# A change to a kernel

A Trainium2 kernel in raw Bass. Each change is traced through the code before it is run; then its result is given, and at the end why.

## The inputs

From the reference program:

~~~python
D_MODEL = 1024
BATCH = 1
SEQ = 512
DEPTH = 2
N_A_LAYERS = DEPTH // 2
N_B_LAYERS = DEPTH - N_A_LAYERS
HEAD_DIM = 64
EPS = 1e-6
ROPE_THETA = 10000.0
MLSTM_HEADS = 4
MLSTM_DV = (3 * D_MODEL // 4) // MLSTM_HEADS
MLSTM_DQK = MLSTM_DV // 2
MLSTM_QK_W = MLSTM_HEADS * MLSTM_DQK
MLSTM_V_W = MLSTM_HEADS * MLSTM_DV
MLSTM_CHUNK = 64
GATE_SOFTCAP = 15.0
M_INIT = -1e30
SWA_Q_HEADS = (3 * D_MODEL // 4) // HEAD_DIM
SWA_KV_HEADS = 4
SWA_Q_W = SWA_Q_HEADS * HEAD_DIM
SWA_KV_W = SWA_KV_HEADS * HEAD_DIM
SWA_WINDOW = 128
MEM_TOKENS = 256
MEM_HEADS = 4
MEM_HEAD_DIM = (D_MODEL // 4) // MEM_HEADS
MEM_W = MEM_HEADS * MEM_HEAD_DIM
A_IN_W = 2 * MLSTM_QK_W + 2 * MLSTM_V_W + 2 * MLSTM_HEADS + MEM_W
B_IN_W = SWA_Q_W + MEM_W
MIX_W = MLSTM_V_W + MEM_W
D_FF = ((8 * D_MODEL // 3 + 255) // 256) * 256
CHUNK = 64
Q_BLOCK = 128
N_MIXERS = 2
HEAD_DIM_2 = 128
N_MEM = 256
MEM_WIDTH = MEM_HEADS * HEAD_DIM_2
MIX_WIDTH = 2 * D_MODEL
CONV_WIDTH = MIX_WIDTH - MEM_WIDTH
def setup_inputs(seed=0):
    out = dict(first_inputs(seed))
    for name, value in second_inputs(seed + 1).items():
        if name != "x":
            out[name + "_2"] = value
    return out
def setup_inputs(seed=0):
    import zlib
    import numpy as np
    out = dict(_drawn_inputs(seed))
    spreads = {}
    factors = {'sinks_b': 6.921,
     'mem_ln_g_2': 7.032,
     'mem_ln_b_2': 8.0,
     'a_conv_b_2': 8.0,
     'a_ln_g_2': 6.067,
     'a_ln_b_2': 8.0,
     'a_post_b_2': 3.908,
     'b_w_mkv_2': 4.938,
     'b_post_b_2': 5.681}
    for name, (base, spread) in spreads.items():
        noise = np.random.default_rng([zlib.crc32(name.encode()), seed]).standard_normal(out[name].shape)
        drawn = base * np.exp(spread * noise) if base else spread * noise
        out[name] = __import__('jax').numpy.asarray(drawn.astype(out[name].dtype))
    for name, factor in factors.items():
        out[name] = (out[name] * factor).astype(out[name].dtype)
    return out
~~~

## The kernel

This version passes the check below. Parts that the changes do not touch are left out, as marked.

~~~python
import math
from contextlib import contextmanager
import numpy as np
import concourse.bass as bass
from concourse import mybir
F32 = mybir.dt.float32
F32R = mybir.dt.float32r
I32 = mybir.dt.int32
ALU = mybir.AluOpType
ACT = mybir.ActivationFunctionType
AX = mybir.AxisListType
ENG = mybir.EngineType
P = 128
D = 1024
KB = D // P
SEQ = 512
NT = SEQ // P
MEMT = 2
MEM = MEMT * P
EPS = 1e-6
LN_EPS = 1e-5
NEG = -1e30
UNIT = 2048
LH, LQK, LV = 4, 96, 192
A_IN = 2 * LH * LQK + 2 * LH * LV + 2 * LH + 256
A_CHUNK = A_IN // 6
COL_V, COL_O = 2 * LH * LQK, 2 * LH * LQK + LH * LV
COL_GATE = COL_O + LH * LV
COL_MQ = COL_GATE + 2 * LH
SOFTCAP = 15.0
SH, SKV, HD = 12, 4, 64
DFF = 2816
FB = DFF // P
CONVW, TAPS = 1536, 31
CB = CONVW // P
AH = 12
IH, IHD = 8, 64
TOPK = SEQ // 4
MIXB = 2048 // P
ALPHA = 4.0 ** 0.25
GC_MEM, GC_LNG, GC_LNB = (0, 8), 16, 24
GC_TAP = 32
GC_CB = GC_TAP + CB * TAPS
GC_CG, GC_CBETA = GC_CB + CB, GC_CB + 2 * CB
N_COLS = GC_CB + 3 * CB
R_MIXPOST, R_FFNPOST = (0, 2048), (1024, 3072)
R_APG, R_APB, R_BPG, R_BPB = 4096, 5120, 6144, 7168
R_MIXPRE, R_FFNPRE, R_KV = (8192, 9216), (10240, 11264), 12288
R_MLSTM = 13312
R_GATE = R_MLSTM + LH * LV
R_SINK = R_GATE + 2 * LH
N_ROWS = R_SINK + SH
K_ID, K_ONE = 0, 128
K_BLOCK = 256
K_TRI, K_SWA, K_CAUS, K_INV = K_BLOCK, K_BLOCK + 128, K_BLOCK + 384, K_BLOCK + 896
K_END_1 = K_INV + 32
K_ADM, K_DIST, K_SLOPE = K_BLOCK, K_BLOCK + 512, K_BLOCK + 1024
N_CONST = K_SLOPE + AH
def alibi_slopes(n):
    p = 2 ** int(math.floor(math.log2(n)))
    return [2.0 ** (-8.0 * (i + 1) / p) for i in range(p)] + \
           [2.0 ** (-4.0 * (2 * i + 1) / p) for i in range(n - p)]
# ... lines 63 to 80 left out
class Signal:
    every = []
    def __init__(self, nc, name):
        self.sem, self.n, self.trip = nc.alloc_semaphore(name), 0, None
        Signal.every.append(self)
    def value(self, more=0):
        n = self.n + more
        return n if self.trip is None else self.trip + n
    def now(self, more=0):
        return self.sem, self.value(more)
    def mark(self, ins, by=1):
        ins.then_inc(self.sem, by)
        return self.expect(by)
    def expect(self, by):
        self.n += by
        return self.now()
@contextmanager
def loop(nc, trips, engines, per_trip):
    before = {s: s.n for s in Signal.every}
    with nc.Fori(0, trips, engines=engines) as i:
        for s, by in per_trip.items():
            s.trip = i * by
        yield i
    real = {s: s.n - before[s] for s in Signal.every if s.n != before[s]}
    assert real == {s: b for s, b in per_trip.items() if b}, {s.sem.name: b for s, b in real.items()}
    for s, by in per_trip.items():
        s.trip, s.n = None, before[s] + trips * by
def weave(*lists):
    at = [((i + 0.5) / len(steps), n, i) for n, steps in enumerate(lists) for i in range(len(steps))]
    for _, n, i in sorted(at):
        lists[n][i]()
def wait(engine, *tokens):
    for sem, value in tokens:
        if isinstance(value, int) and value <= 0:
            continue
        engine.wait_ge(sem, value)
PER_TWO_UNITS = {"split_hi": 2, "split_lo": 2, "unit_used": 2, "raw_even": 16, "raw_odd": 16,
                 "bank0_read": 1, "bank1_read": 1, "bank2_read": 1, "bank3_read": 1}
PER_CONV = {**PER_TWO_UNITS, "group_full": 2, "dve_done": 32}
PER_GATE3 = {**PER_TWO_UNITS, "group_full": 14, "bank4_read": 3, "bank5_read": 3, "bank6_read": 3,
             "bank7_read": 3, "dve_done": 112, "pool_done": 4}
PER_GATE4 = {**PER_TWO_UNITS, "group_full": 50, "bank4_read": 12, "bank5_read": 12, "bank6_read": 12,
             "bank7_read": 12, "act_done": 18, "dve_done": 70, "pool_done": 16}
def build(nc, x_in, mem_in, mem2_in, pos_in, cols_in, rows_in, const_in, weights_in, out):
    pe, act, dve, pool, sp = nc.tensor, nc.scalar, nc.vector, nc.gpsimd, nc.sync
    Signal.every = []
    sig = lambda name: Signal(nc, name)
    loaded = sig("loaded")
    mem_there = [sig("mem_there"), sig("mem2_there")]
    x_there = sig("x_there")
    parked = sig("parked")
    mem_park = nc.dram_tensor("mem_park", (2, P, 2048), F32, kind="Internal").ap()
    stored = sig("stored")
    pooled = sig("pool_loads")
    in_row_a, in_row_b = sig("in_row_a"), sig("in_row_b")
    raw = [sig("raw_even"), sig("raw_odd")]
    hi, lo = sig("split_hi"), sig("split_lo")
    used = sig("unit_used")
    full = sig("group_full")
    free = [sig(f"bank{b}_read") for b in range(8)]
    A, V, G = sig("act_done"), sig("dve_done"), sig("pool_done")
    n_units = weights_in.shape[0]
    at = [16512]
    def place(name, shape, dtype=F32, offset=None):
        size = 4 * int(np.prod(shape[1:]))
        if offset is None:
            offset, at[0] = at[0], at[0] + (size + 31) // 32 * 32
        return nc.alloc_sbuf_tensor_at(name, shape, dtype, offset=offset)
    const = place("const", [P, N_CONST])
    cols = place("cols", [P, N_COLS])
    row_a = place("row_a", [P, D])
    row_b = place("row_b", [P, D])
# ... lines 153 to 161 left out
    XH = place("XH", [P, KB, SEQ], F32R)
    XL = place("XL", [P, KB, SEQ], F32R)
    RAW = [place(f"RAW{j}", [P, UNIT]) for j in range(2)]
    WH = [place(f"WH{j}", [P, UNIT], F32R) for j in range(2)]
    WL = [place(f"WL{j}", [P, UNIT], F32R) for j in range(2)]
    big = at[0]
    BIG = (229344 - big) // 32 * 32
    assert BIG >= 2 * FB * SEQ * 4, BIG
    S_buf = [place(f"S{j}", [P, SEQ], offset=x_base + 2048 * j) for j in range(4)]
    T_buf = [place(f"T{j}", [P, SEQ], offset=x_base + 8192 + 2048 * j) for j in range(4)]
# ... lines 172 to 176 left out
    HH = place("HH", [P, FB, SEQ], F32R, offset=big)
    HL = place("HL", [P, FB, SEQ], F32R, offset=big + FB * SEQ * 4)
# ... lines 179 to 181 left out
    mem_kv1 = [place("mem_kv1_0", [P, 2, 2, 256], offset=big + 41088),
               place("mem_kv1_1", [P, 2, 2, 256], offset=big + 2 * FB * SEQ * 4)]
    assert BIG >= 2 * FB * SEQ * 4 + 4096
    m2_parts = [place(f"m2_{part}", [P, KB, MEM], F32R, offset=big + 16384 + 8192 * j)
                for j, part in enumerate(("high", "low"))]
    mem_kv2 = [place(f"mem_kv2_{l}", [P, 2048], offset=big + 8192 * l) for l in range(2)]
    qkT = place("qkT", [P, 2 * LH, SEQ], offset=big + 45184)
    mixed = place("mixed", [P, NT, D], offset=big + 61568)
    mqT = place("mqT", [P, 2, SEQ], offset=big + 77952)
    q_tok = place("q_tok", [P, NT, D], offset=big)
    kv_tok = place("kv_tok", [P, NT, 2 * SKV * HD], offset=big + 16384)
    kT = place("kT", [P, 2, SEQ], offset=big + 24576)
    kT_swapped = place("kT_swapped", [P, 2, SEQ], offset=big + 28672)
    qT = place("qT", [P, KB, SEQ], offset=big + 45184)
    Y = place("Y", [P, MIXB, SEQ], offset=big)
    gate = place("gate", [P, MIXB, SEQ], offset=big + 32768)
    YH = place("YH", [P, KB, SEQ], F32R, offset=big + 32768)
    misc = big + 65536
    YL = place("YL", [P, KB, SEQ], F32R, offset=misc)
    squared = [place(f"squared{j}", [P, SEQ], offset=misc + 16384 + 2048 * j) for j in range(4)]
    mean = place("mean", [P, SEQ], offset=misc + 24576)[:, :]
    dev = place("dev", [P, SEQ], offset=misc + 26624)[:, :]
    PAD = TAPS - 1
    CH = CB // 2
    conv_in = [place("conv_in_0", [P, CH, SEQ + PAD], offset=big + 32768),
               place("conv_in_1", [P, CH, SEQ + PAD], offset=misc)]
    kv2 = [place("kv2_0", [P, 2048], offset=misc + 13056), place("kv2_1", [P, 2048], offset=misc + 12288)]
    S_mem = [place(f"Sm{j}", [P, MEM], offset=misc + 21248 + 1024 * j) for j in range(4)]
    T_mem = [place(f"Tm{j}", [P, MEM], offset=misc + 25344 + 1024 * j) for j in range(3)]
    assert 65536 + 28416 <= BIG
    row_at = 16512 + 4 * N_CONST // 32 * 32 + 32 * (4 * N_CONST % 32 > 0) + (4 * N_COLS + 31) // 32 * 32
    q_now = [place(f"q_now{j}", [P, P], offset=row_at + 512 * j) for j in range(4)]
    odd_taps = place("odd_taps", [P, SEQ], offset=row_at + 2048)
    dkT = place("dkT", [P, SEQ], offset=misc)
    d_val = place("d_val", [P, NT, P], offset=misc + 2048)
    sel = place("sel", [P, NT, SEQ], offset=misc + 4096)
    qiT = place("qiT", [P, 4, SEQ], offset=misc + 20480)
    wi = place("wi", [P, NT, IH], offset=misc + 28672)
    top8 = place("top8", [P, 8], offset=misc + 28800)
    ranking = [place(f"ranking{j}", [P, SEQ], offset=big + 32768 + 2048 * j) for j in range(2)]
    assert 65536 + 28832 <= BIG
    kiT = place("kiT", [P, SEQ], offset=row_at)
    wiT = place("wiT", [P, SEQ], offset=row_at + 2048)
    dvT = place("dvT", [P, SEQ], offset=row_at + 4096)
    relu = [place(f"relu{j}", [P, SEQ], offset=row_at + 4096 + 2048 * j) for j in range(2)]
    S_dsa = [place(f"Sd{j}", [P, SEQ], offset=o) for j, o in enumerate(
        (misc + 20480, misc + 22528, misc + 24576, row_at + 6144))]
    q_dsa = [place(f"q_dsa{j}", [P, P], offset=misc + 26624 + 512 * j) for j in range(4)]
    T_dsa = [place(f"Td{j}", [P, SEQ], offset=row_at + 2048 * j) for j in range(3)]
    bank = [nc.alloc_psum_tensor(f"bank{b}", [P, SEQ], F32) for b in range(8)]
    ring = [0, 0]
    def product_bank():
        b = ring[0] % 4
        ring[0] += 1
        wait(pe, free[b].now())
        return b
    spare = [4, 4]
    def spare_bank():
        b = spare[0] + ring[1] % spare[1]
        ring[1] += 1
        wait(pe, free[b].now())
        return b
    ident = const[:, K_ID:K_ID + P]
    ones = const[:, K_ONE:K_ONE + P]
    def col(base, k):
        return cols[:, base + k:base + k + 1]
    G.mark(pool.memset(minus_half, -0.5))
    G.mark(pool.memset(rms_eps, EPS))
    wait(pool, G.mark(pool.memset(ln_eps, LN_EPS)))
    pos = place("pos", [P, NT], I32, offset=big + 36864)
    mem_tok = [place(f"mem_tok{m}", [P, MEMT, D], offset=big + 57344 + 8192 * m) for m in range(2)]
    loaded.mark(sp.dma_start(const[:, 0:K_END_1], const_in[:, 0:K_END_1]), 16)
    loaded.mark(sp.dma_start(cols[:, :], cols_in), 16)
    t_loaded = loaded.mark(sp.dma_start(pos[:, :], pos_in), 16)
    t_mem = [there.mark(sp.dma_start(mem_tok[m][:, :, :], src[0].rearrange("(t p) d -> p t d", p=P)), 16)
             for m, (there, src) in enumerate(zip(mem_there, (mem_in, mem2_in)))]
    t_rows = pooled.mark(pool.dma_start(
        small_rows[:, 0:2 * LH + SH],
        rows_in[R_GATE:N_ROWS].rearrange("(a n) -> a n", a=1).partition_broadcast(P)), 16)
    def quiet():
        return [s.now() for s in (A, V, G, full, used, lo, *free)]
    def load_row(dst, start, n=D):
        wait(pool, *quiet())
        src = rows_in[start:start + n].rearrange("(a n) -> a n", a=1).partition_broadcast(P)
        return (in_row_a if dst is row_a else in_row_b).mark(pool.dma_start(dst[:, 0:n], src), 16)
    for j in range(2):
        sp.dma_start(RAW[j][:, :], weights_in[j]).then_inc(raw[j].sem, 16)
# ... lines 269 to 274 left out
    def low_parts_on(engine):
        rest_by[0] = engine
        wait(engine, lo.now())
    def split_next():
        j = hi.n % 2
        if hi.trip is None and hi.n >= n_units:
            return
        wait(act, raw[j].expect(16), used.now())
        t = hi.mark(act.activation(WH[j][:, :], RAW[j][:, :], ACT.Copy))
        wait(rest_by[0], t)
        lo.mark(rest_by[0].tensor_tensor(WL[j][:, :], RAW[j][:, :], WH[j][:, :].bitcast(F32), ALU.subtract))
    def split_pieces():
        state = {}
        def piece(q):
            if q == 0:
                state["slot"] = hi.n % 2
                wait(act, raw[state["slot"]].expect(16), used.now())
            j, s, last = state["slot"], slice(q * UNIT // 4, (q + 1) * UNIT // 4), q == 3
            t = (hi if last else A).mark(act.activation(WH[j][:, s], RAW[j][:, s], ACT.Copy))
            wait(dve, t)
            (lo if last else V).mark(dve.tensor_tensor(WL[j][:, s], RAW[j][:, s], WH[j][:, s].bitcast(F32),
                                                       ALU.subtract))
        return [lambda q=q: piece(q) for q in range(4)]
    def three_passes(ps, ah, al, bh, bl, first, last):
        pe.matmul(ps, ah, bh, start=first, stop=False)
        pe.matmul(ps, ah, bl, start=False, stop=False)
        return pe.matmul(ps, al, bh, start=False, stop=last)
    def unit_steps(n, epilogue, widths=(P, P), first=0, source=(XH, XL), split=True, spread=False):
        state, results, steps = {}, [], []
        def begin():
            state["slot"] = used.n % 2
            wait(pe, (lo.sem, used.value(1)))
        def block(c, w, at, kb):
            if kb == 0:
                state["bank"] = product_bank()
            j, b = state["slot"], state["bank"]
            s = slice(kb * 256 + at, kb * 256 + at + w)
            mm = three_passes(bank[b][0:w, 0:n], WH[j][:, s], WL[j][:, s], source[0][:, kb, first:first + n],
                              source[1][:, kb, first:first + n], kb == 0, kb == KB - 1)
            if kb == KB - 1:
                results.append((b, (used if c == len(widths) - 1 else full).mark(mm)))
        def end():
            epilogue(results)
            if split and not spread:
                split_next()
        at = 0
        steps.append(begin)
        for c, w in enumerate(widths):
            steps += [lambda c=c, w=w, at=at, kb=kb: block(c, w, at, kb) for kb in range(KB)]
            at += w
        if spread:
            for q, piece in enumerate(split_pieces()):
                steps[4 * q + 2] = lambda piece=piece, step=steps[4 * q + 2]: (step(), piece())
        steps.append(end)
        return steps
    def unit_features(n, epilogue, widths=(P, P), first=0):
        for step in unit_steps(n, epilogue, widths, first):
            step()
    def chunk_steps(n, k_blocks, tiles, tokens, epilogue, per_unit=4, first=0, ready=None):
        banks, results = [], []
        def unit(k0, split=True):
            ks = range(k0, min(k0 + per_unit, k_blocks))
            end = ks[-1] == k_blocks - 1
            j = used.n % 2
# ... lines 339 to 361 left out
    def chunk_tokens(*args, **more):
        for step in chunk_steps(*args, **more):
            step()
# ... lines 365 to 367 left out
    def settle():
        dve.tensor_copy(small[:, 204:205], ident[:, 0:1])
    def inverse_root(v, eps):
        t = V.mark(dve.tensor_scalar(v, v, eps, None, ALU.add))
        wait(pool, t)
        t = G.mark(pool.tensor_tensor(v, v, minus_half[:, 0:v.shape[-1]], ALU.pow))
        wait(dve, t)
    def rms_scale(src, tiles, ready, junk=None):
        wait(act, *ready)
        wait(dve, *ready)
# ... lines 378 to 388 left out
        inverse_root(small[:, 0:tiles], EPS)
    def turn_split(src, tiles, ready, g=None, b=None, first=0, target=(XH, XL)):
        n = tiles * P
        wait(pe, *ready)
# ... lines 393 to 416 left out
    def root_on_pool(v, eps, ready):
        wait(pool, *ready)
        wait(pool, G.mark(pool.tensor_tensor(v, v, eps[:, 0:v.shape[-1]], ALU.add)))
        return G.mark(pool.tensor_tensor(v, v, minus_half[:, 0:v.shape[-1]], ALU.pow))
    def turn_tile(src, t, ready):
        wait(pe, *ready)
        banks = []
        for half in range(2):
            k = spare_bank()
            for q in range(4):
                kb = 4 * half + q
                mm = pe.transpose(bank[k][:, q * P:(q + 1) * P], src[:, t, kb * P:(kb + 1) * P], ident)
            banks.append((k, full.mark(mm)))
        return banks
    def parts_of_tile(t, banks):
        for half, (k, token) in enumerate(banks):
            ps = bank[k][:, :].rearrange("p (q n) -> p q n", q=4)
            high = XH[:, 4 * half:4 * half + 4, t * P:(t + 1) * P]
            low = XL[:, 4 * half:4 * half + 4, t * P:(t + 1) * P]
            wait(act, token)
            h = A.mark(act.activation(high, ps, ACT.Copy))
            wait(dve, h)
            free[k].mark(dve.tensor_tensor(low, ps, high.bitcast(F32), ALU.subtract))
    def norm_steps(mix=None, row=None, pre=None, squares=True):
        for e in (act, dve, pool):
            wait(e, *quiet())
        rooted, turned = {}, {}
        def square(t, ready):
            if pre is None or not squares:
                rooted[t] = ready
                return
            wait(act, *ready)
            root = x_root[:, t:t + 1]
            a = A.mark(act.activation(xn[:, t, :], x_res[:, t, :], ACT.Square, scale=1.0 / 32, accum_out=root))
            rooted[t] = [root_on_pool(root, rms_eps, [a])]
# ... lines 452 to 467 left out
        def scale_and_turn(t):
            if pre is None:
                turned[t] = turn_tile(x_res, t, rooted[t])
                return
            wait(dve, pre, *rooted[t])
            v = V.mark(dve.scalar_tensor_tensor(out=xn[:, t, :], in0=x_res[:, t, :], scalar=x_root[:, t:t + 1],
                                                in1=row_b[:, :], op0=ALU.mult, op1=ALU.mult))
            turned[t] = turn_tile(xn, t, [v])
        def both(step):
            if step < NT:
                scale_and_turn(step)
            if step:
                parts_of_tile(step - 1, turned[step - 1])
        return [lambda step=step: both(step) for step in range(NT + 1)]
    def norm_and_turn(*args, **more):
        for step in norm_steps(*args, **more):
            step()
        wait(pe, *[f.now() for f in free[4:]])
    def copy_out(dst, sums=None):
        def epilogue(results):
            for t, (b, token) in enumerate(results):
                wait(act, token)
                ps = bank[b][:, 0:dst(t).shape[-1]]
                copied = act.activation(dst(t), ps, ACT.Copy)
                if sums is None:
                    free[b].mark(copied)
                else:
                    wait(act, A.mark(copied))
                    free[b].mark(act.activation(ps, ps, ACT.Square, scale=1.0 / 32, accum_out=sums(t)))
        return epilogue
    compute = [ENG.PE, ENG.Activation, ENG.DVE]
    def signals(per):
        return {s: per[s.sem.name] for s in Signal.every if s.sem.name in per}
    def weights_per_trip(units, more):
        per = {hi: units, lo: units, used: units, raw[0]: 8 * units, raw[1]: 8 * units}
        for s, by in more.items():
            per[s] = per.get(s, 0) + by
        return per
    def chunks(count, n, k_blocks, tokens, dst, sums=None):
        per = {full: NT - 1, free[0]: 1, free[1]: 1, free[2]: 1, free[3]: 1, A: NT if sums else 0}
        with loop(nc, count, compute, weights_per_trip(-(-k_blocks // 4), per)) as i:
            chunk_tokens(n, k_blocks, NT, tokens,
                         copy_out(lambda t: dst(t, i * n), sums and (lambda t: sums(t, i))))
    squares_of_mix = lambda t, chunk: mix_squares[:, bass.ds(chunk + 2 * t, 1)]
    bank_tokens = lambda: [f.now() for f in free]
    def staggered(count, stages, delays):
        for step in range(count + delays[-1]):
            yield [(stage, step - d) for stage, d in reversed(list(zip(stages, delays))) if 0 <= step - d < count]
    def pipeline(jobs, stages, delays=(0, 2, 3, 4)):
        spare[:] = [0, 8]
        for step in staggered(len(jobs), stages, delays):
            for stage, i in step:
                stage(i, jobs[i])
        spare[:] = [4, 4]
    stat = lambda kind, i: small[:, 16 + 8 * kind + i % 8:17 + 8 * kind + i % 8]
    def turn_probabilities(i, width, ready):
        wait(pe, ready)
        k = spare_bank()
        for c in range(width // P):
            mm = pe.transpose(bank[k][:, c * P:(c + 1) * P], scratch[0][i % len(scratch[0])][:, c * P:(c + 1) * P], ident)
        token = full.mark(mm)
        wait(act, token)
        return free[k].mark(act.activation(scratch[1][i % len(scratch[1])][:, 0:width], bank[k][:, 0:width], ACT.Copy))
    def softmax(i, k, width, scale, token, mask=None, sink=None):
        S = scratch[0][i % len(scratch[0])][:, 0:width]
# ... lines 533 to 551 left out
    def reciprocal_of_sum(i, ready, sink=False, width=0):
        wait(dve, ready)
        if sink:
            wait(dve, V.mark(dve.tensor_tensor(stat(2, i), stat(2, i), stat(3, i), ALU.add)))
        v = V.mark(dve.reciprocal(stat(4, i), stat(2, i)))
        if width:
            wait(dve, v)
            S = scratch[0][i % len(scratch[0])][:, 0:width]
            v = V.mark(dve.tensor_scalar(S, S, stat(4, i), None, ALU.mult))
        return v
# ... lines 562 to 565 left out
        def scores(i, job):
            t, h = job
            r = slice(64 * (h % 2), 64 * (h % 2) + 64)
            k = spare_bank()
            mm = pe.matmul(bank[k][:, 0:MEM], qb(h // 2)[r, t * P:(t + 1) * P], mem_kv1[layer][r, 0, h // 2, :],
                           start=True, stop=True)
            got[i] = softmax(i, k, MEM, HD ** -0.5, full.mark(mm))
        def divide(i, job):
            got[i] = got[i], reciprocal_of_sum(i, got[i])
        def turn(i, job):
            got[i] = got[i][1], turn_probabilities(i, MEM, got[i][0])
        def values(i, job):
            t, h = job
            recip, token = got[i]
            wait(pe, token)
            k = spare_bank()
            for c in range(MEMT):
                mm = pe.matmul(bank[k][:, 0:64], scratch[1][i % len(scratch[1])][:, c * P:(c + 1) * P],
                               mem_kv1[layer][:, 1, c, h * 64:(h + 1) * 64], start=c == 0, stop=c == MEMT - 1)
            wait(dve, full.mark(mm), recip)
            free[k].mark(dve.tensor_scalar(mixed[:, t, 768 + h * 64:832 + h * 64], bank[k][:, 0:64],
                                           stat(4, i), None, ALU.mult))
# ... lines 588 to 597 left out
        def keys(dst):
            def epilogue(results):
                for c, (b, token) in enumerate(results):
                    wait(act, token)
                    free[b].mark(act.activation(dst(c), bank[b][:, 0:MEM], ACT.Copy))
            return epilogue
        def first_block(layer):
            unit_features(MEM, keys(lambda c: mem_kv1[layer][:, 0, c, :]), first=MEM * layer)
            chunk_tokens(256, KB, MEMT, from_x, copy_out(lambda t: mem_kv1[layer][:, 1, t, :]), per_unit=8,
                         first=MEM * layer)
# ... lines 608 to 619 left out
        products = []
# ... lines 621 to 627 left out
            def park(layer=layer, kv=kv):
                wait(act, *bank_tokens())
                parked.mark(act.dma_start(mem_park[layer], kv[:, :]), 16)
# ... lines 631 to 637 left out
    def fetch_memory(layer):
        wait(pool, parked.now(), *quiet())
        return pooled.mark(pool.dma_start(kv2[layer][:, :], mem_park[layer]), 16)
    def layer_norm_stats(src, t):
        for c in range(2):
            v = V.mark(dve.bn_stats(small[:, 108 + 12 * t + 6 * c:114 + 12 * t + 6 * c], src[:, 512 * c:512 * c + 512]))
        wait(dve, v)
        v = V.mark(dve.bn_aggr(small[:, 100 + 2 * t:102 + 2 * t], small[:, 108 + 12 * t:120 + 12 * t]))
        wait(dve, v)
        inverse_root(small[:, 101 + 2 * t:102 + 2 * t], LN_EPS)
    def mlstm():
# ... lines 649 to 703 left out
        def scores(i, job):
            t, h = job
            w = (t + 1) * P
            E = scratch[1][i % len(scratch[1])][:, 0:w]
# ... lines 708 to 733 left out
        def turn(i, job):
            got[i] = got[i][1], turn_probabilities(i, (job[0] + 1) * P, got[i][0])
        def values(i, job):
            t, h = job
            recip, token = got[i]
            wait(pe, token)
            k = spare_bank()
            for s in range(t + 1):
                mm = pe.matmul(bank[k][:, 0:LV], scratch[1][i % len(scratch[1])][:, s * P:(s + 1) * P],
                               proj[:, s, COL_V + h * LV:COL_V + (h + 1) * LV], start=s == 0, stop=s == t)
            wait(act, full.mark(mm), recip)
            m = free[k].mark(act.activation(mixed[:, t, h * LV:(h + 1) * LV], bank[k][:, 0:LV], ACT.Copy,
                                            scale=stat(4, i)))
# ... lines 747 to 818 left out
        for src, blocks, dst in ((q_tok, KB, qT), (kv_tok, 2, kT)):
# ... lines 820 to 833 left out
        def scores(i, job):
            t, h = job
            g = h // 3
            r = slice(64 * (h % 2), 64 * (h % 2) + 64)
            keys = kT if h % 2 == g % 2 else kT_swapped
            w = P if t == 0 else 2 * P
            k = spare_bank()
            mm = pe.matmul(bank[k][:, 0:w], qT[r, h // 2, t * P:(t + 1) * P],
                           keys[r, g // 2, (t + 1) * P - w:(t + 1) * P], start=True, stop=True)
            got[i] = softmax(i, k, w, HD ** -0.5, full.mark(mm), mask=const[:, K_SWA + 256 - w:K_SWA + 256],
                             sink=small_rows[:, 8 + h:9 + h])
        def divide(i, job):
            got[i] = got[i], reciprocal_of_sum(i, got[i], sink=True)
        def turn(i, job):
            got[i] = got[i][1], turn_probabilities(i, P if job[0] == 0 else 2 * P, got[i][0])
# ... lines 849 to 862 left out
    silu = [row_b[:, 0:512], row_b[:, 512:1024]]
# ... lines 864 to 868 left out
                def hidden(results):
                    (bg, tg), (bu, tu) = results
                    wait(act, tg, V.now())
                    a = free[bg].mark(act.activation(silu[j], bank[bg][:, :], ACT.Silu))
                    wait(dve, a, tu, A.now())
                    v = free[bu].mark(dve.tensor_tensor(silu[j], silu[j], bank[bu][:, :], ALU.mult))
                    wait(act, v)
                    a = A.mark(act.activation(HH[:, i * 2 + j, :], silu[j], ACT.Copy))
                    wait(dve, a)
                    V.mark(dve.tensor_tensor(HL[:, i * 2 + j, :], silu[j],
                                             HH[:, i * 2 + j, :].bitcast(F32), ALU.subtract))
# ... lines 880 to 884 left out
    def out_first(layer, row):
        turn_split(mixed, NT, [V.now(), A.now(), *bank_tokens()])
        pre = load_row(row_b, R_FFNPRE[layer])
        chunks(2, 512, KB, from_x, lambda t, c: mix_b[:, t, bass.ds(c, 512)], squares_of_mix)
        norm_and_turn(mix_b, row, pre)
# ... lines 890 to 905 left out
    norm_and_turn(pre=pre, squares=False)
    chunks(2, 512, KB, from_x, lambda t, c: q_tok[:, t, bass.ds(c, 512)])
    row = load_row(row_a, R_MIXPOST[1])
    sliding()
# ... lines 910 to 912 left out
    def feature_units(units, epilogue_of, more, pairs=True):
        per = weights_per_trip(2, {full: 2, free[0]: 1, free[1]: 1, free[2]: 1, free[3]: 1, **more})
        with loop(nc, units // 2, compute, per) as i:
            for j in range(2):
                unit_features(SEQ, epilogue_of(i * 2 + j))
    def to_feature(dst, first, func=ACT.Copy):
        def of(unit):
            def epilogue(results):
                for c, (b, token) in enumerate(results):
                    wait(act, token)
                    free[b].mark(act.activation(dst[:, unit * 2 + (first + c), :], bank[b][:, :], func))
            return epilogue
        return of
    order = [*range(AH, MIXB), *range(AH)]
    ready = {}
    def gated(p):
        c = order[p]
        v = V.mark(dve.tensor_tensor(Y[:, c, :], Y[:, c, :], gate[:, c, :], ALU.mult))
        wait(act, v)
        h, _, k = from_y(p)
        ready[p] = A.mark(act.activation(h[:, k, :], Y[:, c, :], ACT.Copy))
    def low_part(p):
        h, l, k = from_y(p)
        wait(dve, ready[p])
        ready[p] = V.mark(dve.tensor_tensor(l[:, k, :], Y[:, order[p], :], h[:, k, :].bitcast(F32), ALU.subtract))
    def out_chunk(c):
        def epilogue(results):
            for t, (b, token) in enumerate(results):
                x = x_res[:, t, c * 512:(c + 1) * 512]
                wait(dve, token)
                v = free[b].mark(dve.scalar_tensor_tensor(out=x, in0=x, scalar=ALPHA, in1=bank[b][:, :],
                                                          op0=ALU.mult, op1=ALU.add))
                wait(dve, v)
                V.mark(dve.bn_stats(small[:, 108 + 12 * t + 6 * c:114 + 12 * t + 6 * c], x))
        return chunk_steps(512, MIXB, NT, from_y, epilogue, ready=ready)
    def second_norm(gain_and_bias, store):
# ... lines 949 to 954 left out
        def finish(t):
            x = x_res[:, t, :]
            v = V.mark(dve.tensor_scalar(x, x, small[:, 100 + 2 * t:101 + 2 * t], small[:, 101 + 2 * t:102 + 2 * t],
                                         ALU.subtract, ALU.mult))
            wait(dve, v)
            v = V.mark(dve.tensor_tensor(x, x, row_a[:, :], ALU.mult))
            engine, done = (pool, G) if t % 2 else (dve, V)
            wait(engine, v)
            return done.mark(engine.tensor_tensor(x, x, row_b[:, :], ALU.add))
        if store:
            for t in range(NT):
# ... lines 966 to 974 left out
    def staged_jobs(jobs, q_ring, S_ring, T_ring):
        got, read, steps = {}, {}, []
        def stage_query(i, job):
            wait(pool, read[i - 4] if i >= 4 else full.now())
            got[i] = G.mark(pool.tensor_copy(q_ring[i % 4][:, :], job["query"]))
        def scores(i, job):
            wait(pe, got[i])
            w = job["width"]
            k = spare_bank()
            token = read[i] = full.mark(pe.matmul(bank[k][:, 0:w], q_ring[i % 4][:, :], job["keys"], start=True, stop=True))
            mask = None
            if job["bias"] is not None:
                S = S_ring[i % len(S_ring)][:, 0:w]
                wait(dve, token)
                wait(dve, job["bias"](S))
                mask = S
            scratch[:] = [S_ring, T_ring]
            got[i] = softmax(i, k, w, P ** -0.5, token, mask=mask)
        def divide(i, job):
            scratch[:] = [S_ring, T_ring]
            got[i] = reciprocal_of_sum(i, got[i], width=job["width"])
        def turn(i, job):
            scratch[:] = [S_ring, T_ring]
            got[i] = turn_probabilities(i, job["width"], got[i])
        def values(i, job):
            wait(pe, got[i])
            k = spare_bank()
            n = job["width"] // P
            for c in range(n):
                mm = pe.matmul(bank[k][:, 0:P], job["value"](c), T_ring[i % len(T_ring)][:, c * P:(c + 1) * P],
                               start=c == 0, stop=c == n - 1)
            wait(act, full.mark(mm))
            free[k].mark(act.activation(job["out"], bank[k][:, 0:P], ACT.Copy))
        for step in staggered(len(jobs), [stage_query, scores, divide, turn, values], (0, 2, 4, 5, 6)):
            def emit(step=step):
                for stage, i in step:
                    stage(i, jobs[i])
            steps += [emit] + [lambda: None] * (len(step) < 5) * 1
        return steps
    def memory_jobs(t, layer):
        kv = kv2[layer]
        return [{"query": Y[:, AH + h, bass.ds(t * P, P)], "keys": kv[:, h * MEM:(h + 1) * MEM], "width": MEM,
                 "bias": None, "value": lambda c, h=h: kv[:, 1024 + 512 * c + h * P:1024 + 512 * c + (h + 1) * P],
                 "out": Y[:, AH + h, bass.ds(t * P, P)]} for h in range(4)]
    def gate_units(i, spread=False):
        return [step for j in range(2)
                for step in unit_steps(SEQ, to_feature(gate, 0, ACT.Silu)(i * 2 + j), spread=spread)]
    everyone = [ENG.PE, ENG.Activation, ENG.DVE, ENG.Pool]
    fetch_memory(0)
    t_const = pooled.mark(pool.dma_start(const[:, K_BLOCK:N_CONST], const_in[:, K_END_1:]), 16)
    unit_features(SEQ, to_feature(Y, AH)(0))
    unit_features(SEQ, to_feature(Y, AH + 2)(0))
    wait(dve, *quiet())
    for half in conv_in:
        v = V.mark(dve.memset(half[:, :, 0:PAD], 0.0))
    def convolve(out, src, c, n):
        def pair(k):
            for tap in range(k, min(k + 2, TAPS)):
                w = cols[:, bass.ds(c * TAPS + (GC_TAP + tap), 1)]
                acc = odd_taps[:, 0:n] if tap % 2 else out
                if tap == 0:
                    V.mark(dve.tensor_scalar(acc, src(tap), w, cols[:, bass.ds(c + GC_CB, 1)], ALU.mult, ALU.add))
                elif tap == 1:
                    V.mark(dve.tensor_scalar(acc, src(tap), w, None, ALU.mult))
                else:
                    wait(dve, V.now(-1))
                    V.mark(dve.scalar_tensor_tensor(out=acc, in0=src(tap), scalar=w, in1=acc,
                                                    op0=ALU.mult, op1=ALU.add))
        def both():
            wait(dve, V.now())
            V.mark(dve.tensor_tensor(out, out, odd_taps[:, 0:n], ALU.add))
            wait(dve, V.now())
        return [lambda k=k: pair(k) for k in range(0, TAPS, 2)] + [both]
    low_parts_on(pool)
    for half in range(2):
        with loop(nc, CH // 2, everyone, signals(PER_CONV)) as i:
            made = {}
            def glu(j):
                def epilogue(results):
                    (ba, ta), (bg, tg) = results
                    wait(act, tg)
                    a = free[bg].mark(act.activation(silu[j], bank[bg][:, :], ACT.Sigmoid))
                    wait(dve, a, ta)
                    made[j] = free[ba].mark(dve.tensor_tensor(conv_in[half][:, i * 2 + j, PAD:PAD + SEQ], silu[j],
                                                              bank[ba][:, :], ALU.mult))
                return epilogue
            c = i + 3 * half
            first_unit, second_unit = unit_steps(SEQ, glu(0)), unit_steps(SEQ, glu(1))
            taps = convolve(Y[:, c, :], lambda k: conv_in[0][:, c, k:k + SEQ], c, SEQ)
            for step in first_unit:
                step()
            wait(dve, made[0])
            weave(second_unit, taps)
    wait(pe, t_const, *quiet())
    wait(act, V.now())
    wait(pool, *quiet())
    with loop(nc, NT, everyone, signals(PER_GATE3)) as i:
        whole = convolve(Y[:, i + CH, :], lambda k: conv_in[1][:, i, k:k + SEQ], i + CH, SEQ)
        quarters = []
        for j in range(2):
            quarters += convolve(Y[:, CB - 2 + j, bass.ds(i * P, P)],
                                 lambda k, j=j: conv_in[1][:, CH - 2 + j, bass.ds(i * P + k, P)], CB - 2 + j, P)
        weave(gate_units(i), staged_jobs(memory_jobs(i, 0), q_now, S_mem, T_mem), whole + quarters)
    low_parts_on(dve)
    scratch[:] = [S_buf, T_buf]
    for e in (pe, dve, act):
        wait(e, *quiet())
    gain_and_bias = load_row(row_a, R_APG), load_row(row_b, R_APB)
    for p in range(4):
        gated(p)
    for p in range(4):
        low_part(p)
    k = spare_bank()
    for c in range(CB):
        mm = pe.matmul(bank[k][:, :], ones, Y[:, c, :], start=c == 0, stop=c == CB - 1)
    wait(dve, full.mark(mm))
    v = free[k].mark(dve.tensor_scalar(mean, bank[k][:, :], 1.0 / CONVW, None, ALU.mult))
    wait(dve, v)
    chunk = out_chunk(0)
    chunk[0](split=False)
    k = spare_bank()
    squares = {}
    for c in range(CB):
        v = V.mark(dve.tensor_tensor(Y[:, c, :], Y[:, c, :], mean, ALU.subtract))
        wait(act, v)
        if c >= 4:
            wait(act, squares[c - 4])
        a = A.mark(act.activation(squared[c % 4][:, :], Y[:, c, :], ACT.Square))
        wait(pe, a)
        squares[c] = full.mark(pe.matmul(bank[k][:, :], ones, squared[c % 4][:, :], start=c == 0, stop=c == CB - 1))
    split_next()
    wait(dve, squares[CB - 1])
    v = free[k].mark(dve.tensor_scalar(dev, bank[k][:, :], 1.0 / CONVW, LN_EPS, ALU.mult, ALU.add))
    wait(act, v)
    a = A.mark(act.activation(dev, dev, ACT.Sqrt))
# ... lines 1110 to 1113 left out
    def normalized(p):
        c = order[p]
        wait(act, V.mark(dve.tensor_tensor(Y[:, c, :], Y[:, c, :], dev, ALU.mult)))
        smooth[p] = A.mark(act.activation(Y[:, c, :], Y[:, c, :], ACT.Silu, scale=col(GC_CG, c), bias=col(GC_CBETA, c)))
    def gated_after(p):
        wait(dve, smooth[p])
        gated(p)
    for step in staggered(CB, [normalized, gated_after, low_part], (0, 2, 3)):
        for stage, i in step:
            stage(MIXB - CB + i)
    for step in chunk[1:] + out_chunk(1):
        step()
    second_norm(gain_and_bias, False)
    t_kv = fetch_memory(1)
    def into(targets):
        def epilogue(results):
            for (dst, w), (b, token) in zip(targets, results):
                wait(act, token)
                free[b].mark(act.activation(dst, bank[b][0:w, :], ACT.Copy))
        return epilogue
    unit_features(SEQ, into([(kiT[0:IHD, :], IHD), (wiT[0:IH, :], IH)]), widths=(IHD, IH))
# ... lines 1135 to 1142 left out
    wait(act, full.mark(mm))
    free[k].mark(act.activation(d_val[:, :, :], bank[k][:, :].rearrange("p (t d) -> p t d", t=NT), ACT.Copy))
    k = spare_bank()
    for t in range(NT):
# ... lines 1147 to 1151 left out
    V.mark(dve.tensor_copy(sel[:, 0, 0:P], const[:, K_ADM + 384:K_ADM + 512]))
    for e in (pe, dve, act, pool):
        wait(e, *bank_tokens(), V.now())
    last_sum = [(V.sem, 0)] * 2
    summed = {}
    def index_scores(t):
        w = (t + 1) * P
        s = ranking[t % 2][:, 0:w]
        def index_head(h):
# ... lines 1161 to 1167 left out
            if h == 0:
                v = V.mark(dve.tensor_scalar(s, relu[0][:, 0:w], wi[:, t, h:h + 1], None, ALU.mult))
            else:
                v = V.mark(dve.scalar_tensor_tensor(out=s, in0=relu[h % 2][:, 0:w], scalar=wi[:, t, h:h + 1],
                                                    in1=s, op0=ALU.mult, op1=ALU.add))
            last_sum[h % 2] = v
        def admissible():
            wait(dve, last_sum[1])
            summed[t] = V.mark(dve.tensor_tensor(s, s, const[:, K_ADM + 512 - w:K_ADM + 512], ALU.add))
        return [lambda h=h: index_head(h) for h in range(IH)] + [admissible]
    def select(t):
        w = (t + 1) * P
        s = ranking[t % 2][:, 0:w]
        def take8():
            wait(dve, summed[t])
            v = V.mark(dve.max(top8[:, :], s))
            wait(dve, v)
            summed[t] = V.mark(dve.match_replace(s, top8[:, :], s, -3e38))
        def to_mask():
            wait(dve, summed[t])
            V.mark(dve.tensor_scalar(sel[:, t, 0:w], s, -2e38, NEG, ALU.is_gt, ALU.mult))
        return [take8] * (TOPK // 8) + [to_mask]
    weave(unit_steps(SEQ, to_feature(Y, AH)(0)) + unit_steps(SEQ, to_feature(Y, AH + 2)(0)), index_scores(1))
    for t in range(1, NT):
        both = unit_steps(SEQ, to_feature(Y, 4 * (t - 1))(0)) + \
            unit_steps(SEQ, to_feature(Y, 4 * t - 2)(0), split=t < NT - 1)
        weave(both, select(t), *([index_scores(t + 1)] if t + 1 < NT else []))
    for e in (pe, act, dve, pool):
        wait(e, t_kv, *quiet())
    with loop(nc, AH // 3, everyone, signals(PER_GATE4)) as i:
        jobs = []
        memory = memory_jobs(i, 1)
        for g in range(3):
            h = i * 3 + g
            for t in range(NT):
                w = (t + 1) * P
                def bias(S, h=h, t=t, w=w):
                    return V.mark(dve.scalar_tensor_tensor(
                        out=S, in0=const[:, K_DIST + 512 - w:K_DIST + 512],
                        scalar=const[:, bass.ds(h + K_SLOPE, 1)], in1=sel[:, t, 0:w],
                        op0=ALU.mult, op1=ALU.add))
                jobs.append({"query": Y[:, h, t * P:(t + 1) * P], "keys": dkT[:, 0:w], "width": w, "bias": bias,
# ... lines 1210 to 1212 left out
        weave(gate_units(i, spread=True), staged_jobs(jobs, q_dsa, S_dsa, T_dsa))
# ... lines 1214 to 1216 left out
    for e in (dve, act):
        wait(e, *quiet())
    for step in staggered(MIXB, [gated, low_part], (0, 1)):
        for stage, p in step:
# ... lines 1221 to 1225 left out
def pack_weights(a):
    units = []
    def add(block):
        flat = block.reshape(P, -1)
        unit = np.zeros((P, UNIT), np.float32)
        unit[:, :flat.shape[1]] = flat
        units.append(unit)
    def rows_of(w):
        return w.reshape(-1, P, w.shape[1]).transpose(1, 0, 2)
    def token_chunks(w, n, per_unit=4):
        r = rows_of(w)
        for c in range(0, w.shape[1], n):
            for k in range(0, r.shape[1], per_unit):
                add(r[:, k:k + per_unit, c:c + n])
    def feature_blocks(w, pairs):
        r = rows_of(w)
        for p in pairs:
            both = np.zeros((P, KB, 256), np.float32)
            at = 0
            for c, n in p:
                both[:, :, at:at + n] = r[:, :, c:c + n]
                at += n
            add(both)
    def memory_first(w):
        return np.concatenate([w[AH * P:], w[:AH * P]])
    def run(start, blocks):
        return [((start + 2 * P * i, P), (start + 2 * P * i + P, P)) for i in range(blocks // 2)]
# ... lines 1253 to 1258 left out
    def first(layer):
        if layer == 0:
            token_chunks(a["w_in_a"][0], A_CHUNK)
        else:
            token_chunks(a["w_in_b"][0], 512)
        token_chunks(a["w_out"][layer], 512)
        feature_blocks(a["w_ffn_in"][layer], [((j * P, P), (DFF + j * P, P)) for j in range(FB)])
        token_chunks(a["w_ffn_out"][layer], 512)
# ... lines 1267 to 1287 left out
def kernel(**inputs):
# ... lines 1289 to 1291 left out
    def by_feature(v):
        return v.reshape(-1, P).T
    taps = a["a_conv_w_2"][0].reshape(TAPS, CB, P).transpose(2, 1, 0).reshape(P, CB * TAPS)
    cols = np.concatenate(
        [by_feature(v) for v in (a["g_mem"][0], a["g_mem"][1], a["mem_ln_g_2"], a["mem_ln_b_2"])]
        + [taps] + [by_feature(v) for v in (a["a_conv_b_2"][0], a["a_ln_g_2"][0], a["a_ln_b_2"][0])], axis=1)
# ... lines 1298 to 1309 left out
    args = [nc.dram_tensor(n, v.shape, mybir.dt.from_np(v.dtype), kind="ExternalInput").ap()
            for n, v in arrays.items()]
    out = nc.dram_tensor("out", (1, SEQ, D), F32, kind="ExternalOutput").ap()
# ... lines 1313 to 1316 left out
~~~

## The check

Each version is built for the chip and then run in the instruction-level simulator with its race detector on. The run must end, and the outputs must be finite and agree with the reference within bounds. A version can fail by a data race, a semaphore race, a deadlock, NaN or inf, wrong values, a read of memory that it has not written, or a refusal by the build. The simulator fills memory that was never written with NaN and refuses most reads of bytes that still belong to an earlier tile.

## Change 1, to the kernel above

~~~diff
--- before.py
+++ after.py
@@ -114,11 +114,13 @@
         if isinstance(value, int) and value <= 0:
             continue
         engine.wait_ge(sem, value)
+APART_CONV, APART_GATE = 7, 13
 PER_TWO_UNITS = {"split_hi": 2, "split_lo": 2, "unit_used": 2, "raw_even": 16, "raw_odd": 16,
                  "bank0_read": 1, "bank1_read": 1, "bank2_read": 1, "bank3_read": 1}
-PER_CONV = {**PER_TWO_UNITS, "group_full": 2, "dve_done": 32}
+PER_CONV = {**PER_TWO_UNITS, "group_full": 2, "dve_done": 33 - APART_CONV, "act_done": APART_CONV,
+            "pool_done": APART_CONV - 1}
 PER_GATE3 = {**PER_TWO_UNITS, "group_full": 14, "bank4_read": 3, "bank5_read": 3, "bank6_read": 3,
-             "bank7_read": 3, "dve_done": 112, "pool_done": 4}
+             "bank7_read": 3, "dve_done": 113 - APART_GATE, "act_done": APART_GATE, "pool_done": 3 + APART_GATE}
 PER_GATE4 = {**PER_TWO_UNITS, "group_full": 50, "bank4_read": 12, "bank5_read": 12, "bank6_read": 12,
              "bank7_read": 12, "act_done": 18, "dve_done": 70, "pool_done": 16}
 def build(nc, x_in, mem_in, mem2_in, pos_in, cols_in, rows_in, const_in, weights_in, out):
@@ -208,9 +210,11 @@
     kv2 = [place("kv2_0", [P, 2048], offset=misc + 13056), place("kv2_1", [P, 2048], offset=misc + 12288)]
     S_mem = [place(f"Sm{j}", [P, MEM], offset=misc + 21248 + 1024 * j) for j in range(4)]
     T_mem = [place(f"Tm{j}", [P, MEM], offset=misc + 25344 + 1024 * j) for j in range(3)]
-    assert 65536 + 28416 <= BIG
+    assert 65536 + 28416 + 2048 <= BIG
     row_at = 16512 + 4 * N_CONST // 32 * 32 + 32 * (4 * N_CONST % 32 > 0) + (4 * N_COLS + 31) // 32 * 32
     q_now = [place(f"q_now{j}", [P, P], offset=row_at + 512 * j) for j in range(4)]
+    apart_taps = place("apart_taps", [P, SEQ], offset=misc + 28416)
+    products = [place(f"product{j}", [P, SEQ], offset=misc + 21248 + 2048 * j) for j in range(2)]
     odd_taps = place("odd_taps", [P, SEQ], offset=row_at + 2048)
     dkT = place("dkT", [P, SEQ], offset=misc)
     d_val = place("d_val", [P, NT, P], offset=misc + 2048)
@@ -1027,24 +1031,40 @@
     wait(dve, *quiet())
     for half in conv_in:
         v = V.mark(dve.memset(half[:, :, 0:PAD], 0.0))
-    def convolve(out, src, c, n):
+    def convolve(out, src, c, n, apart=0, products=None):
+        own = TAPS - apart
+        before = V.now(), G.now()
+        added = {}
+        def weight(tap):
+            return cols[:, bass.ds(c * TAPS + (GC_TAP + tap), 1)]
         def pair(k):
-            for tap in range(k, min(k + 2, TAPS)):
-                w = cols[:, bass.ds(c * TAPS + (GC_TAP + tap), 1)]
+            for tap in range(k, min(k + 2, own)):
                 acc = odd_taps[:, 0:n] if tap % 2 else out
                 if tap == 0:
-                    V.mark(dve.tensor_scalar(acc, src(tap), w, cols[:, bass.ds(c + GC_CB, 1)], ALU.mult, ALU.add))
+                    V.mark(dve.tensor_scalar(acc, src(tap), weight(tap), cols[:, bass.ds(c + GC_CB, 1)],
+                                             ALU.mult, ALU.add))
                 elif tap == 1:
-                    V.mark(dve.tensor_scalar(acc, src(tap), w, None, ALU.mult))
+                    V.mark(dve.tensor_scalar(acc, src(tap), weight(tap), None, ALU.mult))
                 else:
                     wait(dve, V.now(-1))
-                    V.mark(dve.scalar_tensor_tensor(out=acc, in0=src(tap), scalar=w, in1=acc,
+                    V.mark(dve.scalar_tensor_tensor(out=acc, in0=src(tap), scalar=weight(tap), in1=acc,
                                                     op0=ALU.mult, op1=ALU.add))
+        def other(m):
+            product = products[m % 2] if m else apart_taps
+            wait(act, before[0] if m == 0 else before[1] if m < 3 else added[m - 2])
+            added[m] = A.mark(act.activation(product[:, 0:n], src(own + m), ACT.Copy, scale=weight(own + m)))
+            if m:
+                wait(pool, added[m - 1], added[m])
+                added[m] = G.mark(pool.tensor_tensor(apart_taps[:, 0:n], apart_taps[:, 0:n], product[:, 0:n], ALU.add))
         def both():
             wait(dve, V.now())
-            V.mark(dve.tensor_tensor(out, out, odd_taps[:, 0:n], ALU.add))
-            wait(dve, V.now())
-        return [lambda k=k: pair(k) for k in range(0, TAPS, 2)] + [both]
+            v = V.mark(dve.tensor_tensor(out, out, odd_taps[:, 0:n], ALU.add))
+            wait(dve, v)
+            if apart:
+                wait(dve, added[apart - 1])
+                wait(dve, V.mark(dve.tensor_tensor(out, out, apart_taps[:, 0:n], ALU.add)))
+        return [lambda k=k: pair(k) for k in range(0, own, 2)] + [both], \
+            [lambda m=m: other(m) for m in range(apart)]
     low_parts_on(pool)
     for half in range(2):
         with loop(nc, CH // 2, everyone, signals(PER_CONV)) as i:
@@ -1060,21 +1080,23 @@
                 return epilogue
             c = i + 3 * half
             first_unit, second_unit = unit_steps(SEQ, glu(0)), unit_steps(SEQ, glu(1))
-            taps = convolve(Y[:, c, :], lambda k: conv_in[0][:, c, k:k + SEQ], c, SEQ)
+            taps = convolve(Y[:, c, :], lambda k: conv_in[0][:, c, k:k + SEQ], c, SEQ, APART_CONV, products)
             for step in first_unit:
                 step()
             wait(dve, made[0])
-            weave(second_unit, taps)
+            wait(act, made[0])
+            weave(second_unit, *taps)
     wait(pe, t_const, *quiet())
-    wait(act, V.now())
-    wait(pool, *quiet())
+    for e in (act, dve, pool):
+        wait(e, *quiet())
     with loop(nc, NT, everyone, signals(PER_GATE3)) as i:
-        whole = convolve(Y[:, i + CH, :], lambda k: conv_in[1][:, i, k:k + SEQ], i + CH, SEQ)
+        whole, others = convolve(Y[:, i + CH, :], lambda k: conv_in[1][:, i, k:k + SEQ], i + CH, SEQ,
+                                 APART_GATE, silu)
         quarters = []
         for j in range(2):
             quarters += convolve(Y[:, CB - 2 + j, bass.ds(i * P, P)],
-                                 lambda k, j=j: conv_in[1][:, CH - 2 + j, bass.ds(i * P + k, P)], CB - 2 + j, P)
-        weave(gate_units(i), staged_jobs(memory_jobs(i, 0), q_now, S_mem, T_mem), whole + quarters)
+                                 lambda k, j=j: conv_in[1][:, CH - 2 + j, bass.ds(i * P + k, P)], CB - 2 + j, P)[0]
+        weave(gate_units(i), staged_jobs(memory_jobs(i, 0), q_now, S_mem, T_mem), quarters + whole, others)
     low_parts_on(dve)
     scratch[:] = [S_buf, T_buf]
     for e in (pe, dve, act):
~~~

### Trace

1. Hunks in order.
 - Constants: `APART_CONV, APART_GATE = 7, 13`; `PER_CONV` and `PER_GATE3` get new `dve_done`, `act_done`, `pool_done`.
 - Placement: `apart_taps` at misc+28416, `products` at misc+21248; the assert grows by 2048.
 - `convolve`: the last `apart` taps move to ACT products and Pool sums; it now returns two lists.
 - Conv loop: three woven lists, plus `wait(act, made[0])`.
 - Before the gate loop: act, dve and pool all wait `quiet()`.
 - Gate loop: `whole` takes 13 apart taps with `silu` as products; quarters go first and take `[0]`.

2. Counts in the conv loop. own = 31-7 = 24, so `pair` marks V 24 times and `both` marks it twice: 26 = 33-7. `other` marks A 7 times and G 6 times (m=1..6), matching 7 and 6. The `glu` epilogue marks only `free`, and `split_next` only hi and lo.

3. Counts in the gate loop. The old V total of 112 was 32+64+16. Now own = 18 gives 20, and 20+64+16 = 100 = 113-13. G: 4 from `stage_query` plus 12 is 16 = 3+13. A: 13 from `other`. Does `softmax`, partly left out, mark A here? `PER_GATE3` had no act_done, and the loop assert on real counts passed, so unmasked jobs add none. The spread pieces are absent, since `gate_units(i)` has spread=False.

4. Space. `apart_taps` ends at misc+30464, which is big+96000. The printed parts of `big` are 16512 + const 5184 (1292 floats, rounded) + cols 1760 + rows 8192 = 31648, then XH, XL, RAW, WH and WL at 16384 each = 81920, giving 113568. The left-out lines 153 to 161 hold at least `x_res` (16384) and small buffers. With those, big = 129952+Y and BIG is about 99392-Y, so the assert needs Y ≤ about 3392. The old assert of 94368 allowed Y up to about 5024. `small` reaches column 204 at least, about 830 bytes, and the other visible small names are a few columns each. The total cannot be formed; the printed names leave room.

5. Who else holds these bytes? `conv_in_1` is 6*542*4 = 13008 bytes, ending below misc+13056. `kv2_0` runs from misc+13056 to 21248, and `products` from 21248 to 25344, so the `fetch_memory(0)` DMA does not touch them. `products` overlay `S_mem`, and `T_mem` ends at 28416, where `apart_taps` begins. `mem_kv1_1` (misc+24576 to 28672) and HL (to misc+24576) are earlier users. Is the first ACT write behind their readers? `wait(dve, *quiet())` precedes the pad memsets, and `other(0)` waits `before[0]`, a V token at or after them. That orders it.

6. First conv trip, half 0, i=0. ACT waits `made[0]`, then V, and reads column 0 from tap 24: elements 24 to 535; m=6 reads 30 to 541 of 542. The pad zeros were written by DVE under V tokens. In bounds and written.

7. Trip i=1 reads column 1, written by `glu(1)` of trip 0 after that trip's last V mark. Which wait covers it for ACT? Its token is on another bank's semaphore. ACT waits `made[0]` of trip 1, a later DVE instruction; the Trainium skill's PSUM page gives the VectorE queue as strict FIFO and says engine-attached updates fire on completion. So the later token stands for the earlier write. DVE's own reads of column 1 are behind the same token. Half 1 reads columns 3, 4 and 5 of `conv_in[0]` while writing `conv_in[1]`: disjoint. Within half 0, the writes at 2i+1 never meet column i.

8. Rotation of products. m=0 writes `apart_taps`. m=1 uses product 1 and m=2 product 0, both after `before[1]`, all G of the previous trip. m=3 waits `added[1]`, the Pool sum that read product 1; m=6 waits `added[4]`, which read product 0. Is `added[m-2]` a Pool token? For m≥3, yes, since it was overwritten by `G.mark`. Pool at m=1 waits A tokens 0 and 1; at m=2 it waits its own previous G and the new A. Read-after-write on Pool is therefore awaited.

9. Next trip's m=0 overwrites `apart_taps`. Its last reader is the DVE add in `both`. `before` is taken in the trip, so V is trip*26+n, every V of earlier trips, that add included. The add itself waits `added[apart - 1]`, a G token, so Pool is finished too. The same holds with 100 per trip in the gate loop.

10. Is `added[apart - 1]` emitted before `both` runs? Conv: the last `other` is at 6.5/7 = .929, `both` at 12.5/13 = .962. Gate: quarters give 34 steps and whole 10, so `both` is at 43.5/44 = .989 against 12.5/13 = .962. The key exists, and each printed wait of the new code names an instruction already emitted, so it closes no cycle. Pool's `lo` work sits in the same emission order.

11. Accumulator order on DVE: `V.now(-1)` after tap k-1 covers tap k-2 of the same parity; other V marks between only strengthen it. Quarters before whole share `odd_taps`, but each `both` ends in a wait on its add, so `whole` tap 1 cannot overtake a reader. 24 and 18 are even; with 31, the 16 pairs stop at `own`.

12. Gate loop memory. `silu` is `row_b`; its last reader is the DVE GLU product, covered by the `free` waits in `quiet()`. Gate epilogues write `gate`, not `silu`. `load_row(row_b, R_APB)` after the loop waits A, V and G. `gate` overlays `conv_in_0`, now also read by ACT; A is in `quiet()`. `S_mem` over `products`: Pool's reads are in G, awaited by dve and act before the loop.

13. Operands. `ACT.Copy` with a [P, 1] scale already appears in the `mlstm` values, and ACT already takes `bass.ds` operands as outputs. Whether a register-held scale address on ACT is refused is not stated; DVE uses the same `cols` slice as a scalar. Pool adds SBUF only, F32. `silu[j][:, 0:n]` re-slices an access pattern of width 512. `products = []` at line 620 is indented as a function's local.

14. Arithmetic: 31 taps, bias once, each weight at `GC_TAP + tap`; only the summing order changes.

15. No fault was found. The riskiest new access is ACT's m=0 overwrite of `apart_taps`, closed by `before[0]` together with `wait(dve, added[apart - 1])`. What remains open is the space assert, whose sum includes unprinted lines, and the dynamic ACT scale. The forecast is a pass.

Verdict before the run: it passes the check (chance of passing: 86 in 100).

### Result

The version passed the check.

## Why change 1 passed

A near version failed with a data race:

~~~text
RaceCondition: Single-core race (core 0)
WRITE(row_b_52) without proper synchronization with prior op READ(row_b_52) which is DVE instruction #1175, but this WRITE is only synchronized with DVE instructions through #1174.
Prior Instruction I-9394 : DVE TensorTensor out=[dt.float32@conv_in_1_107_set:R[DVE_tmp_9403][[3252, 128], [1, 512]]] in=[dt.float32@row_b_52_set+512:[[1024, 128], [1, 512]], dt.float32@bank2_set:[[512, 128], [1, 512]]] op=AluOpType.mult  update:S[bank2_read]++1
[cut]
~~~

From that version to this one:

~~~diff
--- before.py
+++ after.py
@@ -115,5 +115,5 @@
             continue
         engine.wait_ge(sem, value)
-APART_CONV, APART_GATE = 9, 17
+APART_CONV, APART_GATE = 7, 13
 PER_TWO_UNITS = {"split_hi": 2, "split_lo": 2, "unit_used": 2, "raw_even": 16, "raw_odd": 16,
                  "bank0_read": 1, "bank1_read": 1, "bank2_read": 1, "bank3_read": 1}
@@ -1088,6 +1088,6 @@
             weave(second_unit, *taps)
     wait(pe, t_const, *quiet())
-    wait(act, V.now())
-    wait(pool, *quiet())
+    for e in (act, dve, pool):
+        wait(e, *quiet())
     with loop(nc, NT, everyone, signals(PER_GATE3)) as i:
         whole, others = convolve(Y[:, i + CH, :], lambda k: conv_in[1][:, i, k:k + SEQ], i + CH, SEQ,
~~~

The place that could most easily break is the first gate-loop trip. There `convolve` gets `silu` as `products`, so `other(1)` makes ACT write `silu[1]`, which is `row_b[:, 512:1024]`. Its wait, `before[1]`, is a Pool token.

The last earlier reader of those bytes is the DVE product in `glu(1)`, which marks only `free[ba]`, never V. It is also emitted after the final V mark: the second unit's end step sits at 17.5/18 = .972, `both` at 12.5/13 = .962. A V token therefore cannot cover it. `for e in (act, dve, pool): wait(e, *quiet())` does, because `quiet()` includes every `free` semaphore.

For ACT the near version had only `wait(act, V.now())` there; its `wait(pool, *quiet())` holds Pool alone. Its message names DVE #1175, a `TensorTensor` into `conv_in_1` reading `row_b_52_set+512` and `bank2`, updating `bank2_read`, with the write ordered only through #1174. That is the `glu(1)` product, one instruction past the last V mark. The message as printed does not name the writer; it is likely ACT's `silu[1]` product.

The rule comes from code and message: a read signalled on one semaphore is not covered by an earlier instruction's token on another. In the passing kernel before the change, the gate loop's printed ACT steps did not write `silu`, and `load_row` waited `quiet()` before rewriting `row_b`. Whether 9 and 17 taps pass with the new waits is not run.

The trace in hindsight. The forecast was right. Step 12 decided it: "its last reader is the DVE GLU product, covered by the `free` waits in `quiet()`", which is the pair behind the near version's race.

Step 15 ranked the `m=0` overwrite of `apart_taps` as riskiest, although the near run broke on the `silu` product.

Step 4 rested on left-out placements, and step 3 on the left-out part of `softmax`. The pass settles the space assert, the loop counts and the build's acceptance of the register-addressed ACT scale. It does not settle how a chip treats that operand.

To carry over. When a change gives an existing scratch buffer a new writer on another engine, find the buffer's last reader and the exact semaphore it increments. Then check that the new writer is behind that increment or, for a compute reader, behind a later compute instruction's token of the reader's engine, not only behind an earlier token on that engine's general counter.
